# A change to a kernel

A Trainium2 kernel in Tile. Each change is traced through the code before it is run; then its result is given, and at the end why.

## The inputs

From the reference program:

~~~python
D_MODEL = 1024
BATCH = 1
SEQ = 2048
DEPTH = 1
HEAD_DIM = 64
N_MIXERS = 4
GROUP_WIDTH = D_MODEL // N_MIXERS
GROUP_HEADS = GROUP_WIDTH // HEAD_DIM
CHUNK = 128
POOL_WINDOWS = (2, 4, 8, 16)
POOL_GROUPS = len(POOL_WINDOWS)
POOL_GROUP_DIM = GROUP_WIDTH // POOL_GROUPS
WINDOW = 128
SWA_Q_HEADS = GROUP_HEADS
SWA_KV_HEADS = 2
SWA_GROUP = SWA_Q_HEADS // SWA_KV_HEADS
SB_HEADS = GROUP_HEADS
SB_BLOCK = 128
N_BUCKETS = 32
MAX_DISTANCE = 128
D_FF = ((8 * D_MODEL // 3 + 255) // 256) * 256
EPS = 1e-6
IN_SIZES = (GROUP_WIDTH, GROUP_WIDTH, GROUP_WIDTH,
            GROUP_WIDTH, SWA_KV_HEADS * HEAD_DIM, SWA_KV_HEADS * HEAD_DIM,
            GROUP_WIDTH, GROUP_WIDTH, GROUP_WIDTH)
D_IN = sum(IN_SIZES)
kernel_name = "hybrid_parallel_headgroup_trunk"
_first_inputs = setup_inputs
_narrow_inputs = setup_inputs
~~~

The reference program's inputs, by name, type and shape:

~~~text
x: float32 [1, 2048, 1024]
w_in: float32 [1, 1024, 2048]
w_out: float32 [1, 1024, 1024]
sgu_w: float32 [1, 4, 128, 128]
sgu_b: float32 [1, 4, 128]
pool_w: float32 [1, 4, 64, 64]
pool_scale: float32 [1, 256]
swa_sinks: float32 [1, 4]
rel_bias: float32 [32, 4]
mix_out_gain: float32 [1, 1024]
norm_mix: float32 [1, 1024]
norm_ffn: float32 [1, 1024]
w_gate_up: float32 [1, 1024, 5632]
w_down: float32 [1, 2816, 1024]
norm_final: float32 [1024]
~~~

## The kernel

This version passes the check below. Parts that the changes do not touch are left out, as marked.

~~~python
import math
from contextlib import ExitStack
import numpy as np
import concourse.bass as bass
import concourse.tile as tile
from concourse import mybir
F32 = mybir.dt.float32
F32R = mybir.dt.float32r
AF = mybir.ActivationFunctionType
ALU = mybir.AluOpType
PSUM = bass.MemoryType.PSUM
P = 128
T = 2048
D = 1024
KT = D // P
DFF = 2816
NF = DFF // P
HD = 64
CH = 512
NCH = T // CH
NB = T // P
SUB = 256
NS = T // SUB
# ... lines 24 to 49 left out
        rows = slice((g % 2) * HD, (g % 2) * HD + HD)
# ... lines 51 to 55 left out
def _layout(inputs):
# ... lines 57 to 79 left out
    a["pool_scale"] = f["pool_scale"]
    a["swa_sinks"] = f["swa_sinks"]
    a["rel_bias"] = f["rel_bias"]
    for n, v in _constants().items():
        a["c_" + n] = v
    return {n: np.ascontiguousarray(v) for n, v in a.items()}
# ... lines 86 to 92 stand in the diff
def _build(nc, tc, A, top):
    V, S, G = nc.vector, nc.scalar, nc.gpsimd
    def load(out, in_):
        nc.sync.dma_start(out, in_)
    const = top.enter_context(tc.tile_pool(name="const", bufs=1))
    dram = top.enter_context(tc.tile_pool(name="dram", bufs=1, space=bass.MemoryType.DRAM))
# ... lines 99 to 105 stand in the diff
    gmix = const.tile([P, KT], F32, name="gmix")
    load(gmix, A["norm_mix"])
    mhalf = const.tile([P, 16], F32, name="mhalf")
    G.memset(mhalf, -0.5)
    ident = const.tile([P, P], F32, name="ident")
    ones = const.tile([P, P], F32, name="ones")
    def rstd(out, ss, n, pool):
        k = ss.shape[-1]
        t = pool.tile([P, k], F32, name="rs_t", tag=f"rs{k}", bufs=2)
        V.tensor_scalar(t, ss, 1.0 / n, EPS, op0=ALU.mult, op1=ALU.add)
        G.tensor_tensor(out, t, mhalf[:, :k], op=ALU.pow)
    def normed(pool, x, g, out):
        ss = pool.tile([P, 1], F32, name="fss", tag="fss", bufs=2)
        S.activation(out, x, AF.Square, accum_out=ss)
        r = pool.tile([P, 1], F32, name="fr", tag="fr", bufs=2)
        rstd(r, ss, D, pool)
        V.scalar_tensor_tensor(out, x, r, g, op0=ALU.mult, op1=ALU.mult)
    psum = top.enter_context(tc.tile_pool(name="psum", bufs=2, space=PSUM))
    rx = const.tile([P, NB], F32, name="rx")
    with ExitStack() as ph1:
        c1 = ph1.enter_context(tc.tile_pool(name="c1", bufs=1, side="left"))
        sb = ph1.enter_context(tc.tile_pool(name="sb", bufs=2, side="left"))
# ... lines 128 to 135 left out
        def raw_tile(shape, name):
            if spare and name == "wraw":
                tag, n = spare.pop(0)
                return sb.tile(shape, F32, name=name, tag=tag, bufs=n)
            return pp.tile(shape, F32, name=name, tag="raw", bufs=3)
        def stats(s):
            ss = pp.tile([P, 2], F32, name="ss")
# ... lines 143 to 150 left out
            for i in range(2):
                dg = pp.tile([P, P], F32, name="dg", tag="k1")
                V.tensor_scalar(dg, ident, rx[:, 2 * s + i:2 * s + i + 1], None, op0=ALU.mult)
                nc.tensor.matmul(bc[:, i * P:(i + 1) * P], ones, dg, start=True, stop=True)
            rbc = pp.tile([P, SUB], F32, name="rbc", tag="rbc", bufs=2)
            S.copy(rbc, bc[:, :SUB])
            load(rbcd[s], rbc)
            return rbc
        def stored_stats(s):
# ... lines 160 to 177 stand in the diff
            for k in range(0, kt, per):
                raw = raw_tile([P, per, n], "wraw")
                load(raw, src[:, k:k + per])
                g = gmix[:, k0 + k:k0 + k + per].rearrange("p (k o) -> p k o", o=1).broadcast_to([P, per, n])
                V.tensor_tensor(raw, raw, g, op=ALU.mult)
                S.copy(w[:, 0, k:k + per], raw)
                eng.tensor_tensor(w[:, 1, k:k + per], raw, w[:, 0, k:k + per].bitcast(F32), op=ALU.subtract)
            return w
        banks = ["mm", "mm", "z", "z", "tr", "tr"]
        def bank_of():
            return psum.tile([P, CH], F32, name="ps", tag=banks.pop(0) if banks else "mm")
        def proj_cm(h, w):
# ... lines 190 to 196 stand in the diff
            return o
        def proj_tm(h, w, n, i):
            ps = bank_of()
# ... lines 200 to 206 stand in the diff
            return o
        def scaled(ps, rbc):
            t = pp.tile([P, SUB], F32, name="sc", tag="k1")
            V.tensor_tensor(t, ps, rbc, op=ALU.mult)
            return t
        def dup_q(t, outs, cols):
            for h in range(2):
                q = outs[h]
                r = slice(h * HD, h * HD + HD)
# ... lines 216 to 225 left out
        def put_v(b, src, scale=1.0):
            src = src.rearrange("p (h d) -> p h d", h=2)
# ... lines 228 to 230 left out
        def stick(c, pair, q):
            ysb = sb.tile([P, 4, 2, HD], F32, name="ysb", tag="ysb", bufs=1)
            acc = [None, None]
            carry = [[1.0] * 4 for _ in range(2)]
            def weights(h, j, i, out):
                n = P * (i + 1) if j == c else CH
                c0 = CH - n
                z = psum.tile([P, CH], F32, name="z", tag="z")
                qs = slice(i * P, (i + 1) * P)
                ks = kstack[h][:, (pair * NCH + j) % KS, :n]
                nc.tensor.matmul(z[:, :n], q[h][:, 0, qs], ks, start=True, stop=False)
                nc.tensor.matmul(z[:, :n], q[h][:, 1, qs], ks, start=False, stop=True)
# ... lines 243 to 250 stand in the diff
                        G.affine_select(out=tl[:, CH - P:CH], in_=tl[:, CH - P:CH], pattern=[[-1, P]],
                                        compare_op=ALU.is_gt, fill=fill, base=0, channel_multiplier=1)
                pr = sb.tile([P, CH + 1], F32, name="pr", tag="pr", bufs=2)
                V.tensor_tensor_scan(pr[:, c0:][:, ::-1], t[:, c0:][:, ::-1], t[:, c0:][:, ::-1],
                                     carry[h][i], op0=ALU.mult, op1=ALU.bypass)
                if j > 0:
                    carry[h][i] = sb.tile([P, 1], F32, name="cr", tag="cr", bufs=12)
                    S.copy(carry[h][i], pr[:, c0:c0 + 1])
                (G if (4 * pair + c, i) in ON_G else V).tensor_tensor(w[:, c0:], w[:, c0:], pr[:, c0 + 1:], op=ALU.mult)
                out.append(w)
            def turn(h, j, kb, wq):
                lo = kb if j == c else 0
                r = slice(lo * P, CH)
                tr = psum.tile([P, CH], F32, name="tr", tag="tr")
# ... lines 265 to 271 left out
            def values(h, j, kb, r, wt):
                vs = vstack[:, 4 * j + kb, h, :]
                first = j == c and kb == 0
                if first:
                    acc[h] = psum.tile([P, CH], F32, name="acc", tag="acc", bufs=1)
                nc.tensor.matmul(acc[h][:, r], vs, wt[:, 0, r], start=first, stop=False)
                nc.tensor.matmul(acc[h][:, r], vs, wt[:, 1, r], start=False, stop=j == 0 and kb == 3)
# ... lines 279 to 285 stand in the diff
                    nc.tensor.matmul(yp[:, i * HD:(i + 1) * HD], accs[:, i * P:(i + 1) * P], stack,
                                     start=True, stop=True)
                S.copy(ysb[:, :, h, :], yp[:, :4 * HD].rearrange("p (i d) -> p i d", d=HD))
            groups = [(h, j) for h in range(2) for j in range(c, -1, -1)]
            prev, late = None, None
            for g in groups + [None]:
                wq = []
                for i in range(4):
# ... lines 294 to 296 left out
                    if prev:
                        now = turn(*prev[0], i, prev[1])
# ... lines 299 to 311 left out
        def make_bias():
            work = raw_tile([P, D], "bwork")
            oh, rb, lh, om = work[:32, :384], work[:32, 896:900], work[:32, 768:896], work[:, 384:768]
            load(rb, A["rel_bias"])
            load(oh, A["c_onehot"])
            load(om, A["c_outside"].broadcast_to([P, 384]))
            for h in range(4):
                V.tensor_copy(lh, rb[:, h:h + 1].broadcast_to([32, P]))
                bp = psum.tile([P, CH], F32, name="bp", tag="ms", bufs=1)
                nc.tensor.matmul(bp[:, :384], lh, oh, start=True, stop=True)
                bs = raw_tile([P, 384], "bs")
                V.tensor_tensor(bs, bp[:, :384], om, op=ALU.add)
                load(biasd[h], bs)
        def mixer_c():
            sinks = fa.tile([P, 4], F32, name="sinks", bufs=1)
            load(sinks, A["swa_sinks"].broadcast_to([P, 4]))
            block = fa.tile([P, 24 * 256], F32, name="block", tag="wv", bufs=1)
# ... lines 329 to 331 left out
            et = block[:, 20 * 256:22 * 256].rearrange("p (h k) -> p h k", h=2)
            cv = block[:, 22 * 256:22 * 256 + 3 * P].rearrange("p (b d) -> p b d", b=3)
            ck = fa.tile([P, 2, P + SUB], F32R, name="ck", tag="v", bufs=1)
            for h in range(4):
# ... lines 336 to 343 stand in the diff
                return rows.rearrange("(o d) t -> o d t", o=1).broadcast_to([2, n, w])
            def swa(s):
                if s > 0:
                    V.tensor_copy(ck[:, :, 0:P], ck[:, :, SUB:].bitcast(F32))
                kr = fa.tile([P, 2, SUB], F32, name="kr", tag="ga")
                for g in range(2):
                    load(kr[:, g], both_halves(cd[s][0, g * HD:(g + 1) * HD, :]))
                S.copy(ck[:, :, P:], kr)
                V.tensor_tensor(ck[HD:, :, P:], kr[HD:], ck[HD:, :, P:].bitcast(F32), op=ALU.subtract)
                lg = lgs[s % 2]
                for g in range(2):
# ... lines 355 to 358 left out
                    for hd in range(2):
                        q.append(fa.tile([P, 2, SUB], F32R, name="cq", tag="gb"))
# ... lines 361 to 388 left out
                for i in range(2):
                    for hd in range(4):
                        S.activation(lg[:, i, hd, :], lg[:, i, hd, :], AF.Exp, bias=nm[:, i, hd:hd + 1],
                                     accum_out=su[:, i, hd:hd + 1])
                V.tensor_tensor(su, su, es, op=ALU.add)
                V.reciprocal(su, su)
                for i in range(2):
                    b = 2 * s + i
                    blocks = [1] if b == 0 else [0, 1]
                    r = slice(blocks[0] * P, 256)
                    o = bank("o")
                    for g in range(2):
                        tr = bank("trc")
                        trv = tr.rearrange("p (h k) -> p h k", h=2)
                        for hd in range(2):
                            for u in blocks:
# ... lines 405 to 420 stand in the diff
            sgw = pp.tile([P, 4, P], F32, name="sgw", tag="cw", bufs=1)
            load(sgw, A["sgu_wT"])
            G.affine_select(out=sgw, in_=sgw, pattern=[[0, 4], [1, P]], compare_op=ALU.is_ge, fill=0.0, base=0,
                            channel_multiplier=-1)
            sgb = pp.tile([P, 4], F32, name="sgb", bufs=1)
            load(sgb, A["sgu_bT"])
            def gelu(ps, r):
                xs = fa.tile([P, 512], F32, name="xs", tag="ga")
# ... lines 429 to 436 left out
            def sgu(s, h, w):
                u = pp.tile([P, 2, 256], F32, name="u", tag="u", bufs=1)
                v = fa.tile([P, 2, 256], F32, name="v", tag="v", bufs=1)
                for i in range(2):
                    ps = proj_tm(h, w, 512, i)
                    yield 5.2
                    g = gelu(ps, rx[:, 2 * s + i:2 * s + i + 1])
                    V.tensor_copy(u[:, i, :], g[:, 0:256])
                    gv = g[:, 256:].rearrange("p (h d) -> p h d", h=4)
                    mu = pp.tile([P, 4], F32, name="mu", tag="mu")
                    V.tensor_reduce(mu, gv, axis=mybir.AxisListType.X, op=ALU.add)
                    V.tensor_scalar(mu, mu, -1.0 / HD, None, op0=ALU.mult)
                    mb = mu.rearrange("p (h o) -> p h o", o=1).broadcast_to([P, 4, HD])
                    V.tensor_tensor(gv, gv, mb, op=ALU.add)
                    sq = pp.tile([P, 256], F32, name="sq", tag="k1")
                    G.tensor_tensor(sq, g[:, 256:], g[:, 256:], op=ALU.mult)
                    vs = pp.tile([P, 4], F32, name="vs", tag="vs")
                    V.tensor_reduce(vs, sq.rearrange("p (h d) -> p h d", h=4), axis=mybir.AxisListType.X, op=ALU.add)
                    rv = pp.tile([P, 4], F32, name="rv", tag="rv")
                    rstd(rv, vs, HD, pp)
                    rb = rv.rearrange("p (h o) -> p h o", o=1).broadcast_to([P, 4, HD])
                    V.tensor_tensor(v[:, i, :].rearrange("p (h d) -> p h d", h=4), gv, rb, op=ALU.mult)
                yield 0.0
                for hd in range(4):
                    r = slice(hd * HD, (hd + 1) * HD)
                    m = psum.tile([P, CH], F32, name="m", tag="ms", bufs=1)
                    mv = m[:, :P].rearrange("p (i d) -> p i d", i=2)
                    nc.tensor.matmul(mv, sgw[:, hd, :], v[:, :, r], start=True, stop=True)
                    V.scalar_tensor_tensor(u[:, :, r], mv, sgb[:, hd:hd + 1], u[:, :, r], op0=ALU.add, op1=ALU.mult)
# ... lines 466 to 478 stand in the diff
            load(phead, A["c_head"])
            hist = [pp.tile([P, 16], F32, name=f"hist{t}", bufs=1) for t in range(2)]
            for t in range(2):
                V.memset(hist[t], 0.0)
            def pool(s, h, ws, rbc):
                yb = pp.tile([P, 2, 256], F32, name="yb", tag="u", bufs=1)
                W = SUB + 16
                for t in range(2):
                    ps = proj_cm(h, ws[t])
# ... lines 488 to 502 left out
                    for half, sm in ((0, sums[-2]), (1, sums[-1])):
                        r = slice(half * HD, half * HD + HD)
                        V.scalar_tensor_tensor(pl[r], sm[r, 16:], pinv[r, t:t + 1], xs[r, 16:],
                                               op0=ALU.mult, op1=ALU.subtract)
                        if s == 0:
                            V.tensor_tensor(pl[r, :16], sm[r, 16:32], phead[r, t, :], op=ALU.mult)
                            V.tensor_tensor(pl[r, :16], pl[r, :16], xs[r, 16:32], op=ALU.subtract)
                    o = psum.tile([P, CH], F32, name="po", tag="ms", bufs=1)
# ... lines 511 to 522 stand in the diff
                raw = ring.tile([P, D], F32, name="oraw", tag="raw", bufs=2)
                load(raw, A["w_out"][k * P:(k + 1) * P, :])
                w = ring.tile([P, 2, D], F32R, name="wo", tag="w")
                S.activation(w[:, 0], raw, AF.Copy, scale=gout[:, k:k + 1])
                V.scalar_tensor_tensor(w[:, 1], raw, gout[:, k:k + 1], w[:, 0].bitcast(F32),
# ... lines 528 to 588 stand in the diff
            due = 0.0
            for cost in main:
                due += cost * ratio
                while due > 0:
                    got = next(fill, None)
                    if got is None:
                        due = -1e9
                    else:
                        due -= got
        def tokens(s):
# ... lines 599 to 613 stand in the diff
                    if cost == 0.0:
                        break
                yield from late
                done[0] = s
                late = now
            yield from late
            done[0] = NS
        def keys_queries(n, s, h, rbc, w_k, w_q):
            half = slice((s % 2) * SUB, (s % 2 + 1) * SUB)
            stack_k(scaled(proj_cm(h, w_k), rbc), [k[:, n % KS, half] for k in kstack])
            yield 2.6
            dup_q(scaled(proj_cm(h, w_q), rbc), q[n], half)
            yield 2.6
# ... lines 627 to 653 stand in the diff
                    rbcs[s + 1] = stats(s + 1)
                if s == NS - 1:
                    w_k1 = split_w(A["w_cm"][4], "w_k")
                    w_q1 = split_w(A["w_cm"][5], "w_q")
                vt = fa.tile([P, 2, 256], F32, name="vt", tag="vt", bufs=1)
                for i in range(2):
                    ps = proj_tm(h, lambda k, u: w_v[:, u, k], 384, i)
                    r = rx[:, 2 * s + i:2 * s + i + 1]
                    put_v(2 * s + i, ps[:, 0:P], r)
                    S.activation(vt[:, i, :], ps[:, P:], AF.Copy, scale=r)
                    yield 3.9
# ... lines 665 to 723 stand in the diff
                    V.tensor_tensor(st[:, max(g - 1, 0)], proj_cm(h, w_c[g]), rbc, op=ALU.mult)
# ... lines 725 to 738 stand in the diff
        def upto(limit):
            while reached[0] < limit:
                got = next(source, None)
                if got is None:
                    return
                if isinstance(got, tuple):
# ... lines 745 to 751 stand in the diff
                pass
# ... lines 753 to 789 stand in the diff
            w = ring.tile([P, 2, D], F32R, name="fw", tag="w")
            S.copy(w[:, 0], raw)
            G.tensor_tensor(w[:, 1], raw, w[:, 0].bitcast(F32), op=ALU.subtract)
            return w
        def row_rstd(x):
            ss = fp.tile([P, 2], F32, name="fss", tag="fss")
            junk = fp.tile([P, CH], F32, name="junk", tag="sg")
            for half in range(2):
                S.activation(junk, x[:, half * CH:(half + 1) * CH], AF.Square, accum_out=ss[:, half:half + 1])
            V.tensor_tensor(ss[:, 0:1], ss[:, 0:1], ss[:, 1:2], op=ALU.add)
            r = fp.tile([P, 1], F32, name="fr", tag="fr")
            rstd(r, ss[:, 0:1], D, fp)
            return r
        def next_x(i):
            b = NT + i
            rows = x2d[b // 4][(b % 4) * P:(b % 4 + 1) * P, :]
            x = fp.tile([P, D], F32, name="h2", tag="h2")
# ... lines 807 to 817 stand in the diff
            for f in range(NF):
                ws = [fsplit(A["w_gu"][f, :, u].rearrange("p k m -> p (k m)")) for u in range(2)]
                pss = [[psum.tile([P, CH], F32, name="gu", tag=("mm", "z")[u]) for _ in range(2)] for u in range(2)]
                def gate_up(u, ns):
                    for k in range(KT):
                        sl = slice(k * P, (k + 1) * P)
# ... lines 824 to 850 left out
                if len(acts) == 2 or f == NF - 1:
                    for i in range(NT):
                        t = slice((i % 4) * P, (i % 4 + 1) * P)
                        for n in range(2):
                            cs = slice(n * CH, (n + 1) * CH)
                            ps = psum.tile([P, CH], F32, name="dn", tag="tr")
                            m = [(a[i // 4][:, ai, t], w[:, wi, cs]) for a, w in acts
                                 for ai, wi in ((0, 0), (0, 1), (1, 0))]
                            for j, (l, r) in enumerate(m):
# ... lines 860 to 866 stand in the diff
                load(gfin, A["norm_final"].broadcast_to([P, D]))
            for i in range(NT):
                r = row_rstd(xa[i])
                V.scalar_tensor_tensor(xa[i], xa[i], r, gfin, op0=ALU.mult, op1=ALU.mult)
                load(A["out"][blk * TB + i * P:blk * TB + (i + 1) * P, :], xa[i])
def kernel(**inputs):
    import concourse.bacc as bacc
    from concourse.bass_utils import run_bass_kernel_spmd
    arrays = _layout(inputs)
    nc = bacc.Bacc("TRN2", target_bir_lowering=False, num_devices=1)
    A = {n: nc.dram_tensor("in_" + n, v.shape, mybir.dt.from_np(v.dtype), kind="ExternalInput").ap()
         for n, v in arrays.items()}
    A["out"] = nc.dram_tensor("out_0", (T, D), F32, kind="ExternalOutput").ap()
# ... lines 880 to 883 left out
~~~

## The check

Each version is built for the chip and then run in the instruction-level simulator with its race detector on. The run must end, and the outputs must be finite and agree with the reference within bounds. A version can fail by a data race, a semaphore race, a deadlock, NaN or inf, wrong values, a read of memory that it has not written, or a refusal by the build. The simulator fills memory that was never written with NaN and refuses most reads of bytes that still belong to an earlier tile. Tile gives a tile its slot at its first write; tiles of one tag take their slots in the order in which the code first writes them, while other ready work may be reordered; a deadlock over slots is found when the kernel is built.

## Change 1, to the kernel above

~~~diff
--- before.py
+++ after.py
@@ -86,7 +86,10 @@
 TB = 1024
 NT = TB // P
 KS = NCH + 1
-ON_G = [(7, 1), (7, 3)]
+ON_G = []
+LEAD = 8
+R7 = 3.0
+MIX = 0.35
 def build(nc, tc, A):
     with ExitStack() as top:
         _build(nc, tc, A, top)
@@ -99,7 +102,7 @@
     yd = [dram.tile([SUB, D], F32, name=f"yd{s}") for s in range(NS)]
     vd = [dram.tile([CH, 256], F32, name=f"vd{c}") for c in range(NCH)]
     x2d = [dram.tile([CH, D], F32, name=f"x2d{c}") for c in range(NCH)]
-    hn = [dram.tile([P, D], F32, name=f"hn{i}") for i in range(NT)]
+    hn = [dram.tile([P, D], F32, name=f"hn{i}") for i in range(NB)]
     biasd = dram.tile([4, P, 384], F32, name="biasd")
     cd = [dram.tile([3, P, SUB], F32, name=f"cd{s}") for s in range(NS)]
     rbcd = [dram.tile([P, SUB], F32, name=f"rbcd{s}") for s in range(NS)]
@@ -160,18 +163,19 @@
             rbc = pp.tile([P, SUB], F32, name="rbc", tag="rbc", bufs=2)
             load(rbc, rbcd[s])
             return rbc
-        def make_h(s, on_v=()):
+        def make_h(s, half, on_v=False):
             tok = slice(s * SUB, (s + 1) * SUB)
+            xr = raw_tile([P, 4, SUB], "xr")
+            load(xr, A["xT"][half * CH:(half + 1) * CH, tok].rearrange("(k p) t -> p k t", p=P))
             out = []
-            for q in range(2):
-                xr = raw_tile([P, 4, SUB], "xr")
-                load(xr, A["xT"][q * CH:(q + 1) * CH, tok].rearrange("(k p) t -> p k t", p=P))
-                h = pp.tile([P, 4, 2, SUB], F32R, name="h", tag="h", bufs=4)
-                S.copy(h[:, :, 0], xr)
-                (V if q in on_v else G).tensor_tensor(h[:, :, 1], xr, h[:, :, 0].bitcast(F32), op=ALU.subtract)
+            for k in (0, 2):
+                h = pp.tile([P, 2, 2, SUB], F32R, name="h", tag="h", bufs=6)
+                S.copy(h[:, :, 0], xr[:, k:k + 2])
+                (V if on_v else G).tensor_tensor(h[:, :, 1], xr[:, k:k + 2], h[:, :, 0].bitcast(F32),
+                                                 op=ALU.subtract)
                 out.append(h)
             return out
-        def split_w(src, name, tag="w", bufs=4, eng=G, k0=0, step=KT):
+        def split_w(src, name, tag="w", bufs=5, eng=G, k0=0, step=KT):
             _, kt, n = src.shape
             w = (fa if tag == "wv" else pp).tile([P, 2, kt, n], F32R, name=name, tag=tag, bufs=bufs)
             per = min(kt, D // n, step)
@@ -190,7 +194,7 @@
             ps = bank_of()
             o = ps[:, :SUB]
             for k in range(KT):
-                hk = h[k // 4][:, k % 4]
+                hk = h[k // 2][:, k % 2]
                 nc.tensor.matmul(o, w[:, 0, k], hk[:, 0], start=k == 0, stop=False)
                 nc.tensor.matmul(o, w[:, 0, k], hk[:, 1], start=False, stop=False)
                 nc.tensor.matmul(o, w[:, 1, k], hk[:, 0], start=False, stop=k == KT - 1)
@@ -200,7 +204,7 @@
             o = ps[:, :n]
             t = slice(i * P, (i + 1) * P)
             for k in range(KT):
-                hk = h[k // 4][:, k % 4, :, t]
+                hk = h[k // 2][:, k % 2, :, t]
                 nc.tensor.matmul(o, hk[:, 0], w(k, 0), start=k == 0, stop=False)
                 nc.tensor.matmul(o, hk[:, 0], w(k, 1), start=False, stop=False)
                 nc.tensor.matmul(o, hk[:, 1], w(k, 0), start=False, stop=k == KT - 1)
@@ -243,8 +247,7 @@
                 t = tfix[tcount[0] % 2]
                 tcount[0] += 1
                 S.activation(t[:, c0:CH], z[:, :n], AF.Sigmoid, scale=-0.125)
-                spare_q = pair == 1 and c == NCH - 1 and i == 3
-                w = sb.tile([P, CH], F32, name="s", tag="dq" if spare_q else "s", bufs=4 if spare_q else 6)
+                w = sb.tile([P, CH], F32, name="s", tag="s", bufs=6)
                 S.activation(w[:, c0:], z[:, :n], AF.Sigmoid, scale=0.125)
                 if j == c:
                     for tl, fill in ((t, 1.0), (w, 0.0)):
@@ -279,7 +282,7 @@
                 if j == 0 and kb == 3:
                     finish(h)
             def finish(h):
-                accs = sb.tile([P, CH], F32, name="accs", tag="accs", bufs=1)
+                accs = sb.tile([P, CH], F32, name="accs", tag="s", bufs=6)
                 S.copy(accs, acc[h])
                 yp = psum.tile([P, CH], F32, name="yp", tag="acc", bufs=1)
                 for i in range(4):
@@ -336,8 +339,7 @@
                 flat = biasd[h].rearrange("p j -> (p j)")
                 load(bias[:, h, :], flat[127:127 + P * 383].rearrange("(p j) -> p j", j=383)[:, :256])
             def bank(name):
-                tag, n = {"z": (("mm", 2), ("z", 2)), "trc": (("ms", 1), ("ms", 1)),
-                          "o": (("mm", 2), ("acc", 1))}[name][alone[0]]
+                tag, n = {"z": ("z", 2), "trc": ("ms", 1), "o": ("mm", 2)}[name]
                 return psum.tile([P, CH], F32, name=name, tag=tag, bufs=n)
             def both_halves(rows):
                 n, w = rows.shape
@@ -405,16 +407,15 @@
                                 nc.tensor.transpose(trv[:, hd, u * P:(u + 1) * P],
                                                     lg[:, i, 2 * g + hd, u * P:(u + 1) * P], ident)
                         S.copy(et[:, :, r], trv[:, :, r])
-                        yield 0.45
                         for hd in range(2):
                             for u in blocks:
                                 nc.tensor.matmul(o[:, (2 * g + hd) * HD:(2 * g + hd + 1) * HD],
                                                  et[:, hd, u * P:(u + 1) * P], cv[:, i + u, g * HD:(g + 1) * HD],
                                                  start=u == blocks[0], stop=u == 1)
-                        yield 0.45
                     ob = o[:, :256].rearrange("p (h d) -> p h d", h=4)
                     sb_ = su[:, i, :].rearrange("p (h o) -> p h o", o=1).broadcast_to([P, 4, HD])
                     V.tensor_tensor(lg[:, i, 0].rearrange("p (h d) -> p h d", h=4), ob, sb_, op=ALU.mult)
+                    yield 1.8
                 store_y(s, 512, 768, lg[:, :, 0])
             return swa
         def mixer_a():
@@ -466,13 +467,14 @@
                 store_y(s, 0, 256, u)
             return sgu
         def mixer_b():
-            cw = pp.tile([P, 4, P], F32, name="cw", tag="cw", bufs=1)
-            poolw, pscale = cw[:, 0:2], cw[:, 2:4]
+            poolw = pp.tile([P, 2, P], F32, name="poolw", bufs=1)
             V.memset(poolw, 0.0)
             for g in range(4):
                 r = slice((g % 2) * HD, (g % 2) * HD + HD)
                 load(poolw[r, g // 2, r], A["pool_w"][g])
-            load(pscale.rearrange("p t d -> p (t d)"), A["pool_scale"].broadcast_to([P, 256]))
+            pscale = pp.tile([P, 2 * P], F32, name="pscale", tag="k1")
+            load(pscale, A["pool_scale"].broadcast_to([P, 256]))
+            V.tensor_tensor(poolw, poolw, pscale.rearrange("p (t d) -> p t d", t=2), op=ALU.mult)
             pinv = pp.tile([P, 2], F32, name="pinv", bufs=1)
             load(pinv, A["c_inv"])
             phead = pp.tile([P, 2, 16], F32, name="phead", bufs=1)
@@ -511,12 +513,10 @@
                     for i in range(2):
                         nc.tensor.matmul(o[:, i * P:(i + 1) * P], pl[:, i * P:(i + 1) * P], poolw[:, t, :],
                                          start=True, stop=True)
-                    sc = pscale[:, t].rearrange("p (o d) -> p o d", o=1).broadcast_to([P, 2, P])
-                    V.tensor_tensor(yb[:, :, t * P:(t + 1) * P], o[:, :SUB].rearrange("p (i d) -> p i d", i=2), sc,
-                                    op=ALU.mult)
+                    S.copy(yb[:, :, t * P:(t + 1) * P], o[:, :SUB].rearrange("p (i d) -> p i d", i=2))
                 store_y(s, 256, 512, yb)
             return pool
-        def load_wo():
+        def load_wo(ring):
             gout = ring.tile([P, KT], F32, name="gout", bufs=1)
             load(gout, A["mix_out_gain"])
             for k in range(KT):
@@ -528,61 +528,83 @@
                                        op0=ALU.mult, op1=ALU.subtract)
                 wo.append(w)
                 yield
-        def split_T(src, dst, banks=(("tr", 2), ("tr", 2))):
+        def turned(src, dst, bank):
+            tag, n = bank
+            tr = psum.tile([P, CH], F32, name="ytr", tag=tag, bufs=n)
+            for k in range(4):
+                nc.tensor.transpose(tr[:, k * P:(k + 1) * P], src[:, k * P:(k + 1) * P], ident)
+            trv = tr.rearrange("p (k t) -> p k t", k=4)
+            S.copy(dst[:, :, 0, :], trv)
+            V.tensor_tensor(dst[:, :, 1, :], trv, dst[:, :, 0, :].bitcast(F32), op=ALU.subtract)
+        def fill_h(pool, i, b, banks):
+            x = pool.tile([P, D], F32, name="h2", tag="h2")
+            load(x, hn[b])
             for half in range(2):
-                tag, n = banks[half]
-                tr = psum.tile([P, CH], F32, name="ytr", tag=tag, bufs=n)
-                for k in range(4):
-                    kk = half * 4 + k
-                    nc.tensor.transpose(tr[:, k * P:(k + 1) * P], src[:, kk * P:(kk + 1) * P], ident)
-                trv = tr.rearrange("p (k t) -> p k t", k=4)
-                S.copy(dst[half][:, :, 0, :], trv)
-                V.tensor_tensor(dst[half][:, :, 1, :], trv, dst[half][:, :, 0, :].bitcast(F32), op=ALU.subtract)
-        def halves(hT, i):
-            return [hT[:, half * 4:half * 4 + 4, :, i * P:(i + 1) * P] for half in range(2)]
-        def out_proj(op, wo, hT):
-            def prepare(b):
-                y = op.tile([P, D], F32, name="y", tag="y")
-                load(y, yd[b // 2][(b % 2) * P:(b % 2 + 1) * P, :])
-                xr = op.tile([P, D], F32, name="xres", tag="xres")
-                load(xr, A["x"][b * P:(b + 1) * P, :])
-                ss = op.tile([P, 4], F32, name="oss", tag="oss")
-                junk = psum.tile([P, CH], F32, name="junk", tag="tr")
-                for m in range(4):
-                    S.activation(junk[:, :256], y[:, m * 256:(m + 1) * 256], AF.Square, accum_out=ss[:, m:m + 1])
-                r = op.tile([P, 4], F32, name="orr", tag="orr")
+                turned(x[:, half * CH:(half + 1) * CH], hT[:, half * 4:half * 4 + 4, :, i * P:(i + 1) * P], banks[half])
+        def out_proj(op, wo, gffn, yT_tile):
+            def normed_y(b, half):
+                y = op.tile([P, CH], F32, name="y", tag="y", bufs=4)
+                load(y, yd[b // 2][(b % 2) * P:(b % 2 + 1) * P, half * CH:(half + 1) * CH])
+                ss = op.tile([P, 2], F32, name="oss", tag="oss")
+                for m in range(2):
+                    junk = op.tile([P, 256], F32, name="junk", tag="junk", bufs=1)
+                    S.activation(junk, y[:, m * 256:(m + 1) * 256], AF.Square, accum_out=ss[:, m:m + 1])
+                r = op.tile([P, 2], F32, name="orr", tag="orr")
                 rstd(r, ss, 256, op)
-                for m in range(4):
+                for m in range(2):
                     V.tensor_scalar(y[:, m * 256:(m + 1) * 256], y[:, m * 256:(m + 1) * 256], r[:, m:m + 1], None,
                                     op0=ALU.mult)
-                yT = [op.tile([P, 4, 2, P], F32R, name="yT", tag="yT", bufs=3) for _ in range(2)]
-                split_T(y, yT)
-                return y, xr, yT
-            def finish(b, y, xr):
+                return y
+            def turned_y(b, y):
+                yT = yT_tile(b)
+                turned(y, yT, ("tr", 2))
+                return yT
+            def product(ps, n, yT, half):
+                cs = slice(n * CH, (n + 1) * CH)
+                for k in range(4):
+                    w = wo[half * 4 + k]
+                    first, last = half == 0 and k == 0, half == 1 and k == 3
+                    nc.tensor.matmul(ps, yT[:, k, 0, :], w[:, 0, cs], start=first, stop=False)
+                    nc.tensor.matmul(ps, yT[:, k, 0, :], w[:, 1, cs], start=False, stop=False)
+                    nc.tensor.matmul(ps, yT[:, k, 1, :], w[:, 0, cs], start=False, stop=last)
+            def bank():
+                return psum.tile([P, CH], F32, name="ops", tag="mm")
+            yield -1
+            ready = [normed_y(0, half) for half in range(2)]
+            for b in range(NB):
+                held = b == NB - 4
+                if not held and b % 2 == 1 and b + 1 < NB:
+                    yield -1 - (b + 1) // 2
+                xr = op.tile([P, D], F32, name="xres", tag="xres", bufs=1)
+                load(xr, A["x"][b * P:(b + 1) * P, :])
+                yT = [turned_y(b, ready[0])]
+                if held:
+                    pss = [bank() for _ in range(2)]
+                    for n in range(2):
+                        product(pss[n], n, yT[0], 0)
+                    yield None
+                    yT.append(turned_y(b, normed_y(b, 1)))
+                else:
+                    yT.append(turned_y(b, ready[1]))
+                ready = [normed_y(b + 1, half) for half in range(1 if b == NB - 5 else 2)] if b + 1 < NB else None
+                yield 0.9
+                for n in range(2):
+                    ps = pss[n] if held else bank()
+                    for half in range(held, 2):
+                        product(ps, n, yT[half], half)
+                    V.tensor_tensor(xr[:, n * CH:(n + 1) * CH], ps, xr[:, n * CH:(n + 1) * CH], op=ALU.add)
+                    yield 5.5
                 load(x2d[b // 4][(b % 4) * P:(b % 4 + 1) * P, :], xr)
-                if b < TB // P:
-                    normed(op, xr, gffn, y)
-                    split_T(y, halves(hT, b))
-            yield -NS
-            ready = prepare(0)
-            for b in range(NB):
-                y, xr, yT = ready
-                if b + 1 < NB:
-                    if (b + 1) % 2 == 0:
-                        yield (b + 1) // 2 - NS
-                    ready = prepare(b + 1)
-                    yield 0.9
-                for half in range(2):
-                    cs = slice(half * CH, (half + 1) * CH)
-                    ps = psum.tile([P, CH], F32, name="ops", tag="mm")
-                    for k in range(KT):
-                        yk = yT[k // 4][:, k % 4]
-                        nc.tensor.matmul(ps, yk[:, 0, :], wo[k][:, 0, cs], start=k == 0, stop=False)
-                        nc.tensor.matmul(ps, yk[:, 0, :], wo[k][:, 1, cs], start=False, stop=False)
-                        nc.tensor.matmul(ps, yk[:, 1, :], wo[k][:, 0, cs], start=False, stop=k == KT - 1)
-                    V.tensor_tensor(xr[:, cs], ps, xr[:, cs], op=ALU.add)
-                    yield 5.5
-                finish(b, y, xr)
+                if b < NT:
+                    ss = op.tile([P, 2], F32, name="oss", tag="oss")
+                    for n in range(2):
+                        junk = op.tile([P, CH], F32, name="junk", tag="y", bufs=4)
+                        S.activation(junk, xr[:, n * CH:(n + 1) * CH], AF.Square, accum_out=ss[:, n:n + 1])
+                    V.tensor_tensor(ss[:, 0:1], ss[:, 0:1], ss[:, 1:2], op=ALU.add)
+                    r = op.tile([P, 1], F32, name="xrs", tag="xrs")
+                    rstd(r, ss[:, 0:1], D, op)
+                    V.scalar_tensor_tensor(xr, xr, r, gffn, op0=ALU.mult, op1=ALU.mult)
+                    load(hn[b], xr)
         def new_q():
             return [sb.tile([P, 2, CH], F32R, name="dq", tag="dq", bufs=4) for _ in range(2)]
         def merge(main, fill, ratio):
@@ -599,15 +621,13 @@
             return slice(s * SUB, (s + 1) * SUB), slice((s % 2) * SUB, (s % 2 + 1) * SUB)
         fps = ExitStack()
         fas = ExitStack()
-        fa = fas.enter_context(tc.tile_pool(name="feeda", bufs=2, side="right", reuse_waits="tile"))
+        fa = fas.enter_context(tc.tile_pool(name="feeda", bufs=2, side="left", reuse_waits="tile"))
         pp = fps.enter_context(tc.tile_pool(name="feed", bufs=2, side="right", reuse_waits="tile"))
         q, vts = {}, {}
-        done, alone, projected = [0], [0], [0]
+        done = [0]
         def attend(swa):
             late = iter(())
             for s in range(NS):
-                while projected[0] <= s:
-                    yield 0.1
                 now = swa(s)
                 for cost in now:
                     yield cost
@@ -627,27 +647,25 @@
         def feed():
             yield ("chunk", 0)
             spare.extend([("dq", 4)] * 4 + [("wt", 2)] * 2)
-            hs = {0: make_h(0, (1,))}
+            h = make_h(0, 0) + make_h(0, 1, True)
             w_k = split_w(A["w_cm"][0], "w_k", eng=V, step=4)
             w_q = split_w(A["w_cm"][1], "w_q", eng=V)
             load(ident, A["c_ident"])
             load(ones, A["c_ones"])
             rbcs = {0: stats(0)}
             w_v = split_w(A["w_v"], "w_v", "wv", 1)
-            w_b = [split_w(A["w_cm"][2 + t], f"w_b{t}", eng=V) for t in range(2)]
+            w_c = [split_w(A["w_cm"][6 + t], f"w_c{t}", eng=V) for t in range(3)]
             spare.clear()
             load(stack, A["c_stack"])
             q[0] = new_q()
-            pool = mixer_b()
             for s in range(NS):
                 c = s // 2
                 half = slice((s % 2) * SUB, (s % 2 + 1) * SUB)
                 if s % 2 == 0 and c > 0:
                     yield ("chunk", c)
                     q[c] = new_q()
-                hs[(s + 1) % NS] = make_h((s + 1) % NS)
+                nh = make_h((s + 1) % NS, 0)
                 yield 0.5
-                h = hs.pop(s) if s else hs.pop(0)
                 rbc = rbcs.pop(s)
                 yield from keys_queries(c, s, h, rbc, w_k, w_q)
                 if s + 1 < NS:
@@ -665,59 +683,6 @@
                 load(vd[c][half, :].rearrange("(b p) d -> p b d", p=P), vt)
                 if s == NS - 1:
                     w_a = [split_w(A["w_a"][:, 0:6], "w_a", "wv", 1)]
-                yield from pool(s, h, w_b, rbc)
-                if s == 3:
-                    make_bias()
-            w_a.append(split_w(A["w_a"][:, 6:8], "w_a", k0=6))
-            w_c = [split_w(A["w_cm"][6], "w_c")]
-            sgu = mixer_a()
-            def wa(k, u):
-                return w_a[k // 6][:, u, k % 6]
-            def load_v(c):
-                vts[c] = fa.tile([P, 4, P], F32, name="vt", tag="vt", bufs=1)
-                load(vts[c], vd[c][:, 0:P].rearrange("(b p) d -> p b d", p=P))
-            late = [iter(())]
-            def gate(s):
-                now = sgu(s, hs[s], wa)
-                for cost in now:
-                    yield cost
-                    if cost == 0.0:
-                        break
-                yield from late[0]
-                late[0] = now
-            yield ("chunk", NCH)
-            q[NCH] = new_q()
-            hs[1] = make_h(1)
-            yield 0.5
-            load_v(0)
-            yield from keys_queries(NCH, 0, hs[0], stored_stats(0), w_k1, w_q1)
-            yield from keys_queries(NCH, 1, hs[1], stored_stats(1), w_k1, w_q1)
-            for s in range(2):
-                yield from gate(s)
-                hs.pop(s)
-                hs[s + 2] = make_h(s + 2)
-                yield 0.5
-            for s in (2, 3):
-                yield from gate(s)
-            for c in range(1, NCH):
-                yield ("chunk", NCH + c)
-                q[NCH + c] = new_q()
-                load_v(c)
-                for s in (2 * c, 2 * c + 1):
-                    yield from keys_queries(NCH + c, s, hs.pop(s), stored_stats(s), w_k1, w_q1)
-                    n = (s + 2) % NS
-                    hs[n] = make_h(n)
-                    yield 0.5
-                if c + 1 < NCH:
-                    for s in (2 * c + 2, 2 * c + 3):
-                        yield from gate(s)
-            yield from late[0]
-            yield ("chunk", 2 * NCH)
-            w_c += [split_w(A["w_cm"][6 + g], "w_c") for g in (1, 2)]
-            sw.append(attend(mixer_c()))
-            for s in range(NS):
-                h = hs.pop(s)
-                rbc = stored_stats(s)
                 for g in range(3):
                     if g < 2:
                         st = pp.tile([P, g + 1, SUB], F32, name="st", tag=("k1", "u")[g], bufs=2 - g)
@@ -725,14 +690,46 @@
                     yield 2.6
                     if g != 1:
                         load(cd[s][g - g // 2:g + 1].rearrange("g p t -> p g t"), st)
-                    for _ in range({4: 3, 5: 3, 6: 3}.get(s, 0) if not alone[0] else 0):
-                        cost = next(sw[0])
-                        if cost:
-                            yield cost
-                projected[0] = s + 1
-                if s + 2 < NS:
-                    hs[s + 2] = make_h(s + 2)
+                h = nh + make_h((s + 1) % NS, 1)
+                if s == 3:
+                    make_bias()
+            w_b = [split_w(A["w_cm"][2 + t], f"w_b{t}") for t in range(2)]
+            w_a.append(split_w(A["w_a"][:, 6:8], "w_a", k0=6))
+            sgu = mixer_a()
+            pool = mixer_b()
+            def wa(k, u):
+                return w_a[k // 6][:, u, k % 6]
+            def load_v(c):
+                vts[c] = fa.tile([P, 4, P], F32, name="vt", tag="vt", bufs=1)
+                load(vts[c], vd[c][:, 0:P].rearrange("(b p) d -> p b d", p=P))
+            for s in range(NS):
+                c = s // 2
+                if s % 2 == 0:
+                    yield ("chunk", NCH + c)
+                    q[NCH + c] = new_q()
+                    load_v(c)
+                rbc = stored_stats(s)
+                if s + 1 < NS:
+                    nh = make_h(s + 1, 0)
                     yield 0.5
+                last = s == NS - 1
+                if not last:
+                    yield from keys_queries(NCH + c, s, h, rbc, w_k1, w_q1)
+                gate = sgu(s, h, wa)
+                for cost in gate:
+                    yield cost
+                    if cost == 0.0:
+                        break
+                if last:
+                    sw.append(attend(mixer_c()))
+                    yield from keys_queries(NCH + c, s, h, rbc, w_k1, w_q1)
+                    yield from gate
+                    for _ in range(LEAD):
+                        yield next(sw[0])
+                yield from pool(s, h, w_b, rbc)
+                yield from gate
+                if not last:
+                    h = nh + make_h(s + 1, 1)
         sw = []
         source = feed()
         reached = [0]
@@ -745,7 +742,7 @@
                     reached[0] = got[1]
                 else:
                     yield got
-        ratios = (38 / 10.8, 38 / 21.6, 38 / 32.4, 52 / 43.2, 31 / 10.8, 31 / 21.6, 1.0, 1.0)
+        ratios = (38 / 10.8, 38 / 21.6, 38 / 32.4, 42 / 43.2, 42 / 10.8, 42 / 21.6, 42 / 32.4, R7)
         for n in range(2 * NCH):
             c, pair = n % NCH, n // NCH
             for _ in upto(n + 1):
@@ -753,37 +750,75 @@
             if pair:
                 for i in range(4):
                     put_v(4 * c + i, vts[c][:, i, :])
-            merge(stick(c, pair, q[n]), upto(n + 2 if n < 6 else 99), ratios[n])
-        ph1.close()
-        alone[0] = 1
-        ring = top.enter_context(tc.tile_pool(name="ring", bufs=8, side="left", reuse_waits="tile"))
-        wo = []
-        rows = load_wo()
+            if n < 2 * NCH - 1:
+                merge(stick(c, pair, q[n]), upto(n + 2), ratios[n])
         for _ in upto(99):
-            next(rows, None)
-            for _ in range(3):
-                next(sw[0])
-        for _ in rows:
             pass
         fps.close()
-        with tc.tile_pool(name="ph3", bufs=2, side="right", reuse_waits="tile") as p3:
-            fh = top.enter_context(tc.tile_pool(name="fh", bufs=1, side="left", reuse_waits="tile"))
-            hT = fh.tile([P, KT, 2, TB], F32R, name="hT", tag="hT")
-            gffn = fh.tile([P, D], F32, name="gffn", tag="g")
-            load(gffn, A["norm_ffn"].broadcast_to([P, D]))
-            need = 0
-            for cost in out_proj(p3, wo, hT):
-                if cost < 0.0:
-                    need = int(cost) + NS + 1
-                    while done[0] < need:
-                        next(sw[0], None)
+        ring = top.enter_context(tc.tile_pool(name="ring", bufs=8, side="right", reuse_waits="tile"))
+        out = ExitStack()
+        p3 = out.enter_context(tc.tile_pool(name="ph3", bufs=2, side="right", reuse_waits="tile"))
+        gf = sb.tile([P, D], F32, name="gf", tag="dq", bufs=4)
+        load(gf, A["norm_ffn"].broadcast_to([P, D]))
+        wo = []
+        late_pool = []
+        def yT_tile(b):
+            if b <= NB - 4:
+                return ring.tile([P, 4, 2, P], F32R, name="yT", tag="raw", bufs=2)
+            return late_pool[0].tile([P, 4, 2, P], F32R, name="yT", tag="yT", bufs=4)
+        def mixed():
+            for _ in load_wo(ring):
+                for _ in range(4):
+                    yield next(sw[0])
+            for cost in out_proj(p3, wo, gf, yT_tile):
+                if cost is None:
+                    yield None
+                elif cost < 0:
+                    while done[0] < -cost:
+                        yield next(sw[0])
                 else:
-                    due = cost * 0.35
+                    yield cost
+                    due = cost * MIX
                     while due > 0:
-                        due -= next(sw[0], 1e9)
+                        got = next(sw[0], 1e9)
+                        due -= got
+                        if got < 1e9:
+                            yield got
+        def before_hold():
+            for cost in tail:
+                if cost is None:
+                    held[0] = 1
+                    return
+                yield cost
+        held = [0]
+        tail = mixed()
+        merge(stick(NCH - 1, 1, q[2 * NCH - 1]), before_hold(), ratios[-1])
+        if not held[0]:
+            for _ in before_hold():
+                pass
+        for _ in sw[0]:
+            pass
         fas.close()
+        ph1.close()
+        fh = top.enter_context(tc.tile_pool(name="fh", bufs=1, side="left", reuse_waits="tile"))
+        hT = fh.tile([P, KT, 2, TB], F32R, name="hT", tag="hT")
+        gffn = fh.tile([P, D], F32, name="gffn", tag="g")
+        load(gffn, A["norm_ffn"].broadcast_to([P, D]))
+        with tc.tile_pool(name="ph4", bufs=2, side="left", reuse_waits="tile") as p4:
+            late_pool.append(p4)
+            todo = list(range(NT))
+            due = 0.0
+            for cost in tail:
+                due += cost
+                while todo and due > 3.5:
+                    i = todo.pop(0)
+                    fill_h(p4, i, i, (("z", 2), ("z", 2)))
+                    due -= 4.0
+            for i in todo:
+                fill_h(p4, i, i, (("z", 2), ("z", 2)))
+        out.close()
     with ExitStack() as ph4:
-        fp = ph4.enter_context(tc.tile_pool(name="fp", bufs=2, side="right", reuse_waits="tile"))
+        fp = ph4.enter_context(tc.tile_pool(name="fp", bufs=2, side="left", reuse_waits="tile"))
         def fsplit(src):
             raw = ring.tile([P, D], F32, name="fraw", tag="raw", bufs=2)
             load(raw, src)
@@ -807,11 +842,7 @@
             load(x, rows)
             r = row_rstd(x)
             V.scalar_tensor_tensor(x, x, r, gffn, op0=ALU.mult, op1=ALU.mult)
-            load(hn[i], x)
-        def next_h(i):
-            x = fp.tile([P, D], F32, name="h2", tag="h2")
-            load(x, hn[i])
-            split_T(x, halves(hT, i), (("acc", 1), ("ms", 1)))
+            load(hn[b], x)
         for blk in range(T // TB):
             xa = []
             acts = []
@@ -860,7 +891,7 @@
                                 nc.tensor.matmul(ps, l, r, start=j == 0, stop=j == len(m) - 1)
                             V.tensor_tensor(xa[i][:, cs], ps, xa[i][:, cs], op=ALU.add)
                         if f == NF - 1 and blk == 0:
-                            next_h(i)
+                            fill_h(fp, i, NT + i, (("acc", 1), ("ms", 1)))
                     acts = []
             if blk == 0:
                 gfin = fh.tile([P, D], F32, name="gfin", tag="g")
~~~

### Trace

1. Inventory of the diff, in order.
- Constants: `ON_G` emptied; `LEAD`, `R7`, `MIX` added. `hn` grows to `NB` DRAM tiles.
- `make_h` builds one half as two `[P, 2, 2, SUB]` tiles, tag `h`, bufs 6. `split_w` gets bufs 5. `proj_cm` and `proj_tm` index by `k // 2`.
- `stick`: `w` is always tag `s`; `accs` moves into tag `s`.
- `bank` in the windowed mixer has fixed tags `z`, `ms`, `mm`, with fewer yields.
- `mixer_b`: `poolw` is scaled by `pscale` up front; the output goes `S.copy(yb[...], o...)`.
- `load_wo(ring)`, `turned`, `fill_h` and `out_proj` are rewritten with half tiles and a held block.
- `feeda` moves left. `feed` is reordered: the first loop does `w_c`, the second does keys, sgu and pool in every trip.
- The tail overlaps the last `stick` with the output projection; `ring` and `ph3` go right, `fh`, `ph4` and `fp` left; `hn[b]` and `fill_h` replace `hn[i]` and `next_h`.

2. `hn`. The projection writes `hn[b]` for b = 0..7, and `fill_h(p4, i, i, ...)` reads those. `next_x` writes `hn[NT + i]`, and `fill_h(fp, i, NT + i, ...)` reads 8..15. Every index is below 16.

3. Tiles of tag `h`. One tile is 2·2·256·4 = 4096 B, six are 24576 B, against four of 8192 B before. At s = 0 four are live, `nh` takes the fifth and sixth, and the final `make_h((s + 1) % NS, 1)` takes the slots of the first two tiles of the old `h`. All their readers stand earlier: keys, `proj_tm` and `w_c` in the first loop; keys, sgu projections and pool in the second. The second half of `sgu` does not read `h`. At s = 7 of the second loop no new `h` is made. For `k // 2`, k = 7 gives tile 3, index 1, and the list has four tiles. Indices and slots agree.

4. `accs` in tag `s`. `finish(h)` writes it from `acc[h]` and reads it in the `yp` matmuls at once. Could it wait on a `w` that waits on `acc`? The `w` tiles feed `turn` and `values`, and those of the group being finished were all turned before `finish`. Lines 265 to 271, 294 to 296 and 299 to 311 are left out, so the exact count cannot be closed; no cycle shows in the printed lines.

5. Second loop, s = 0, in code order. `gate = sgu(s, h, wa)` is advanced through two yields of 5.2 and then 0.0, where `if cost == 0.0: break` leaves it suspended. At that point `u` (`tag="u", bufs=1`, pool `pp`) has been written by `V.tensor_copy(u[:, i, :], ...)`, and its remaining accesses lie behind the suspension: `V.scalar_tensor_tensor(u[:, :, r], mv, ...)` four times, and `store_y(s, 0, 256, u)`.

6. Since `last` is false, `yield from pool(s, h, w_b, rbc)` comes next. `pool` takes `yb = pp.tile([P, 2, 256], ..., tag="u", bufs=1)`: the same pool, tag and single slot. Its first write is `S.copy(yb[:, :, t * P:(t + 1) * P], o[...])` at t = 0. That write must wait until `u` is released, meaning after the four products and the store in the remainder of `gate`, which the code writes after the pool call.

7. Can reordering resolve this? A later instruction may run ahead when it is ready. The earlier version depended on this: its `gate(s)` wrote `u` of trip s ahead of the second half of trip s-1, and that half needed nothing from the new `u`. So the question is whether the second half of `sgu` here needs anything behind the blocked copy.

8. It needs `m = psum.tile([P, CH], F32, name="m", tag="ms", bufs=1)`. `pool` uses `o = psum.tile([P, CH], F32, name="po", tag="ms", bufs=1)`, the same single bank. First writes within the tag follow code order: `po` at t = 0, `po` at t = 1, then `m` for hd = 0.
- `po` t = 0 is written by its matmuls, and its reader is the `S.copy` into `yb`.
- That copy waits for the slot held by `u`.
- `po` t = 1 waits for `po` t = 0 to be released, hence for that copy.
- `m` comes after `po` t = 1 in the tag, so it waits too.
- The products that read `m` are the last uses of `u` but for the store, so `u` is never released.
The chain closes: copy to `yb` → release of `u` → `m` → bank `ms` → copy to `yb`.

9. Could a line between open the cycle? Lines 488 to 502 are left out, but they stand before `po` and cannot move the later uses of `u` ahead. The `yield from gate` placed before `pool` runs only under `if last`, at s = 7. For s = 0..6 the order is first half, pool, rest. Breaking out of the `for` does not finish the generator, because the name `gate` keeps it. In the earlier code `pool` ran in the first loop, away from `sgu`, so no `u` of the gate was open across it.

10. `poolw` is zeroed, loaded, then multiplied by `pscale` per output column; the scale factors out of the product over the contracted rows, so the values stand. `pscale` is 1024 B in tag `k1`, the width of the other tiles there.

11. Tail. At b = 13 the yield is -8, and `next(sw[0])` would run off the end if `done[0]` were below 8; but b = 12 is the held block, and `for _ in sw[0]` drains before b = 13, so `done[0]` is NS. The 32 bare `next(sw[0])` calls in the `load_wo` loop plus `LEAD` need enough yields from `swa`; lines 361 to 388 are left out, so that count stays open.

12. Pool order: left closes `fa`, then `ph1`, before `fh` and `ph4`; right closes `fps` before `ring`, then `out`. Nested correctly. The space total cannot be formed with lines left out.

13. Weighing. The cycle in steps 6 to 8 exists in trips s = 0..6 under any permitted schedule, as it rests only on single-slot tags and their order of first writes. The open yield count and the unseen space are only possible faults. The forecast is a slot deadlock, found when the kernel is built, between `u`/`yb` on tag `u` and `po`/`m` on tag `ms`.

Verdict before the run: it deadlocks (chance of passing: 4 in 100).

### Result

The version deadlocked.

~~~text
DeadlockException: Deadlock detected!
Tile block_7088 (needed by I-7090, InstDMACopy from kernel.py::99) is waiting for a slot of tag 'wv' of pool 'feeda' (bufs=1); all of that tag's slots are held by w_a_3141.
Tile h_4578 (needed by I-4579, InstTensorCopy from kernel.py::173) is waiting for a slot of tag 'h' (without tag= or offset=, a tile's tag is its name) of pool 'feed' (bufs=6); all of that tag's slots are held by h_3345, h_3348, h_3992, h_3995, h_4002, h_4005.
Tile xr_5006 (needed by I-5007, InstDMACopy from kernel.py::99) is waiting for a slot of tag 'raw' of pool 'feed' (bufs=3); all of that tag's slots are held by xr_4576, xr_4612, xr_4996.
Tile rbc_5004 (needed by I-5005, InstDMACopy from kernel.py::99) is waiting for a slot of tag 'rbc' (without tag= or offset=, a tile's tag is its name) of pool 'feed' (bufs=2); all of that tag's slots are held by rbc_3998, rbc_4610.
Tile yb_3783 (needed by I-3877, InstTensorCopy from kernel.py::516) is waiting for a slot of tag 'u' of pool 'feed' (bufs=1); all of that tag's slots are held by u_3535.
Tile pnx_3961 (needed by I-3962, InstTensorTensor from kernel.py::501) is waiting for a slot of tag 'v' of pool 'feeda' (bufs=1); all of that tag's slots are held by v_3536.
Tile ps_4169 (needed by I-4170, InstMatmult from kernel.py::208) is waiting for a slot of tag 'mm' of pool 'psum' (bufs=2); all of that tag's slots are held by ps_4016, ps_4096.
If the tiles on a line above must be live at the same time, raise bufs= for their tag or give some of them another tag.
  line 911, in kernel: with tile.TileContext(nc, **TCKW) as tc:
~~~

## Trying a fix

Steps 6 to 8 found it: `yb_3783` waits for `u_3535`. Outside them, `pnx_3961` waits for `v_3536`, tag `v`. A repair must finish `gate` before `pool`, and in the last trip start `swa` after `pool`, because `ck` holds that slot and `trc` follows `po` on `ms`.

~~~diff
--- before.py
+++ after.py
@@ -724,9 +724,9 @@
                     sw.append(attend(mixer_c()))
                     yield from keys_queries(NCH + c, s, h, rbc, w_k1, w_q1)
-                    yield from gate
+                yield from gate
+                yield from pool(s, h, w_b, rbc)
+                if last:
                     for _ in range(LEAD):
                         yield next(sw[0])
-                yield from pool(s, h, w_b, rbc)
-                yield from gate
                 if not last:
                     h = nh + make_h(s + 1, 1)
~~~

Finishing `gate` releases `u` and `v` before `yb` and `pnx` need them, and `m` precedes `po` on `ms`. The first write of `ck`, in `swa(0)`, now follows the last `pnx`. Counts of `next(sw[0])` are unchanged. The remaining risks are the tail, where `swa` shares `z` and `mm`, and the space of `ring`, `ph3` and `fh`, which cannot be totalled from the printed lines. A pass is more likely than not. Chance of passing: 72 in 100.

The patched version passed the check.

The run confirms that the patch cures the fault for the check, with counts and space that fit; it was not run on a chip. "A repair must finish `gate` before `pool`" is too strong, and so is its demand that `swa` start after `pool`: separate slots for the clashing tiles and banks could also serve. The patch gives up `pool` as work between the halves of `gate`, and the `LEAD` steps ahead of the last `pool`. No run tested that last move alone.

## Why change 1 failed

By the stated rule, tiles of one tag are first written in code order, while ready work of other tags may be reordered. So work placed after `pool` cannot run ahead where it needs a new tile of a tag in which a tile of `pool` still waits for its first write, or one whose slots are all held. Here `m` comes behind both `po` tiles on one bank, and a slot is released only by its tile's last use. The message names the wait of `yb` for `u` but no tile waiting on `ms`; that link is read from the printed code.

The same rule covers the single slot of tag `v` in `feeda`. The tile that `pool` takes there is allocated in left-out lines, so how its wait reaches `po` is likely, not shown.

Before the change `pool` ran in the first loop, before any gate was open.

On a chip. The build stops while the instructions are being ordered, so no program exists and nothing reaches a chip.

The trace in hindsight. Steps 5 to 8 decided it and hold. Step 10 is false in "the width of the other tiles there": `dg` in `k1` takes 512 B, against 1024 B for `pscale`; no effect. Steps 4, 9, 11 and 12 met left-out lines; none carried the finding.

The trace missed the second pair, on tag `v`, where the allocation in `pool` is not printed. It also missed the last trip, where the `LEAD` calls write `ck`, tag `v`, bufs 1, before `pool` runs: a likely second deadlock, not run alone. The patched version runs `pool` before those calls, so it lacks that order.

Its pass also settles what steps 4, 11 and 12 left open: `accs` in tag `s`, the yield count and the space all hold.

To carry over. When a suspended generator is resumed after another routine instead of before it, list the tiles it still holds and the tags from which its remainder needs new ones, PSUM banks included. Then check whether the routine in between needs a slot that only the remainder can free, while the remainder waits for a tile that comes behind that routine's tiles in some tag. Single-slot tags are where this comes up soonest, but a tag of several slots can fill in the same way.
